# A change to a kernel

A Trainium2 kernel in raw Bass. Each change is traced through the code before it is run; then its result is given, and at the end why.

## The inputs

From the reference program:

~~~python
D_MODEL = 1024
BATCH = 1
SEQ = 1024
DEPTH = 2
CHUNK = 64
N_META = 16
N_A_LAYERS = DEPTH // 2
N_B_LAYERS = DEPTH - N_A_LAYERS
GDN_HEADS = 8
GDN_HEAD_DIM = 128
GDN_WIDTH = GDN_HEADS * GDN_HEAD_DIM
CONV_WIDTH = 4
SB_HEADS = 16
SB_HEAD_DIM = 64
SB_WIDTH = SB_HEADS * SB_HEAD_DIM
SB_BLOCK = 128
D_FF = -(-(8 * D_MODEL) // (3 * 256)) * 256
GDN_IN_COLS = 4 * GDN_WIDTH + 2 * GDN_HEADS
EPS = 1e-6
kernel_name = "yoco_gdn_stickbreaking_hybrid"
_drawn_inputs = setup_inputs
def setup_inputs(seed: int = 0) -> dict:
    key = jax.random.key(seed)
    ks = jax.random.split(key, 20)
    f32 = jnp.float32
    dense = lambda k, shape, fan_in: jax.random.normal(k, shape, f32) * (fan_in ** -0.5)
    gain = lambda k, shape: 1.0 + 0.02 * jax.random.normal(k, shape, f32)
    dt = jnp.exp(jax.random.uniform(ks[5], (N_A_LAYERS, GDN_HEADS), f32, math.log(1e-3), math.log(1e-1)))
    return {
        "x": jax.random.normal(ks[0], (BATCH, SEQ, D_MODEL), f32),
        "meta_tokens": jax.random.normal(ks[1], (N_META, D_MODEL), f32),
        "gdn_norm_g": gain(ks[2], (N_A_LAYERS, D_MODEL)),
        "gdn_w_in": dense(ks[3], (N_A_LAYERS, D_MODEL, GDN_IN_COLS), D_MODEL),
        "gdn_conv_w": dense(ks[4], (N_A_LAYERS, CONV_WIDTH, 3 * GDN_WIDTH), CONV_WIDTH),
        "gdn_a_log": jnp.log(jax.random.uniform(ks[6], (N_A_LAYERS, GDN_HEADS), f32, 1.0, 16.0)),
        "gdn_dt_bias": dt + jnp.log(-jnp.expm1(-dt)),
        "gdn_onorm_g": gain(ks[7], (N_A_LAYERS, GDN_HEAD_DIM)),
        "gdn_w_out": dense(ks[8], (N_A_LAYERS, GDN_WIDTH, D_MODEL), GDN_WIDTH),
        "kv_norm_g": gain(ks[9], (D_MODEL,)),
        "w_kv": dense(ks[10], (D_MODEL, 2 * SB_WIDTH), D_MODEL),
        "sb_norm_g": gain(ks[11], (N_B_LAYERS, D_MODEL)),
        "sb_w_q": dense(ks[12], (N_B_LAYERS, D_MODEL, SB_WIDTH), D_MODEL),
        "sb_w_o": dense(ks[13], (N_B_LAYERS, SB_WIDTH, D_MODEL), SB_WIDTH),
        "ffn_norm_g": gain(ks[14], (DEPTH, D_MODEL)),
        "ffn_w_gate_up": dense(ks[15], (DEPTH, D_MODEL, 2 * D_FF), D_MODEL),
        "ffn_w_down": dense(ks[16], (DEPTH, D_FF, D_MODEL), D_FF),
        "final_norm_g": gain(ks[17], (D_MODEL,)),
    }
def setup_inputs(seed=0):
    import zlib
    import numpy as np
    out = dict(_drawn_inputs(seed))
    spreads = {}
    factors = {'gdn_onorm_g': 4.438,
     'kv_norm_g': 5.395,
     'sb_norm_g': 8.0,
     'ffn_norm_g': 3.021,
     'final_norm_g': 2.872}
    for name, (base, spread) in spreads.items():
        noise = np.random.default_rng([zlib.crc32(name.encode()), seed]).standard_normal(out[name].shape)
        drawn = base * np.exp(spread * noise) if base else spread * noise
        out[name] = __import__('jax').numpy.asarray(drawn.astype(out[name].dtype))
    for name, factor in factors.items():
        out[name] = (out[name] * factor).astype(out[name].dtype)
    return out
~~~

## The kernel

This version passes the check below. Parts that the changes do not touch are left out, as marked.

~~~python
import concourse.bass as bass
from concourse import mybir
from contextlib import ExitStack
F32 = mybir.dt.float32
F32R = mybir.dt.float32r
BF16 = mybir.dt.bfloat16
ALU = mybir.AluOpType
ACT = mybir.ActivationFunctionType
D = 1024
KT = D // 128
SEQ = 1024
META = 16
L = SEQ + META
GH, GD = 8, 128
FF = 2816
EPS = 1e-6
C = 104
# ... lines 18 to 26 left out
ALL_CH = [(0, 348), (348, 346), (694, 346)]
SEQ_CH = [(META, 512), (META + 512, 512)]
SEQ_NCH = [(META + 256 * i, 256) for i in range(4)]
FG = FF // 256
# ... lines 31 to 39 left out
P_IN = Phase(32, 4, ALL_CH, None)
P_GO = Phase(8, 4, ALL_CH, P_IN)
P_F0 = Phase(6 * FG, 6, ALL_CH, P_GO, 4 * FG)
P_KV = Phase(16, 4, ALL_CH, P_F0)
P_Q = Phase(8, 4, SEQ_CH, P_KV)
P_O = Phase(8, 4, SEQ_CH, P_Q)
# ... lines 46 to 83 left out
def trunk(nc, x, meta_tokens, gdn_norm_g, gdn_w_in, gdn_conv_w, gdn_a_log, gdn_dt_bias, gdn_onorm_g,
# ... lines 85 to 92 left out
    w_in = gdn_w_in[0].rearrange("(k p) n -> p k n", p=128)
# ... lines 94 to 100 left out
    with ctx:
        def sem(name):
            return ctx.enter_context(nc.semaphore(name))
        def keep(name, shape, dt=F32):
            return ctx.enter_context(nc.sbuf_tensor(name, shape, dt))
        hT = keep("hT", [128, KT, L])
        ident = keep("ident", [128, 128])
        ones = keep("ones", [128, 128])
        identb = keep("identb", [128, 128], BF16)
        maskb = keep("maskb", [128, 128], BF16)
        pvec = keep("pvec", [128, 121 + 24])
        epsc = keep("epsc", [128, 4])
        CONV, GN, ON, KVN, SBN, FN, FIN = 0, 96, 104, 105, 113, 121, 137
        with ExitStack() as a:
            def over_x(name, shape, dt=F32):
                return a.enter_context(nc.sbuf_tensor(name, shape, dt))
            with ExitStack() as b:
# ... lines 118 to 131 stand in the diff
                gts = b.enter_context(nc.sbuf_tensor("gts", [C, NC, 8], F32))
                gT = b.enter_context(nc.sbuf_tensor("gT", [8 * NC, C], F32))
            with ExitStack() as b:
                raw45 = [b.enter_context(nc.sbuf_tensor(f"raw{s}", [128, D], F32)) for s in (4, 5)]
            WL45 = [over_x(f"WL{s}", [128, D], F32R) for s in (4, 5)]
            WH45 = [over_x(f"WH{s}", [128, D], F32R) for s in (4, 5)]
            gact = over_x("gact", [128, L])
            aact = over_x("aact", [128, L])
            AH = over_x("AH", [128, 2, L], F32R)
            AL = over_x("AL", [128, 2, L], F32R)
# ... lines 142 to 147 left out
        with ExitStack() as a:
            def att_x(name, shape, dt=F32):
                return a.enter_context(nc.sbuf_tensor(name, shape, dt))
# ... lines 151 to 166 left out
        with ExitStack() as a:
            def head_only(name, shape):
                return a.enter_context(nc.sbuf_tensor(name, shape, F32))
# ... lines 170 to 178 left out
        XL = keep("XL", [128, KT, L], F32R)
        with ExitStack() as a:
            rs = a.enter_context(nc.sbuf_tensor("rs", [128, L], F32))
            sqa = a.enter_context(nc.sbuf_tensor("sqa", [128, L], F32))
            sqt = a.enter_context(nc.sbuf_tensor("sqt", [128, 512], F32))
        with ExitStack() as a:
            def gdn_const(name, shape, dt=F32):
                return a.enter_context(nc.sbuf_tensor(name, shape, dt))
            tri = gdn_const("tri", [C, C])
            negm = gdn_const("negm", [C, C])
# ... lines 189 to 197 stand in the diff
            def key_query(tag):
                with ExitStack() as b:
                    kr = [b.enter_context(nc.sbuf_tensor(f"kraw{tag}{i}", [128, L], F32)) for i in range(2)]
                return (kr, [att(f"KL{tag}{i}", [128, L], F32R) for i in range(2)],
                        [att(f"KH{tag}{i}", [128, L], F32R) for i in range(2)],
# ... lines 203 to 219 left out
        with ExitStack() as a:
            def core(name, shape, dt=F32):
                return a.enter_context(nc.sbuf_tensor(name, shape, dt))
# ... lines 223 to 254 left out
        WH = [keep(f"WH{s}", [128, D], F32R) for s in range(4)] + WH45
        YH = keep("YH", [128, KT, L], F32R)
        YL = keep("YL", [128, KT, L], F32R)
        PS = ctx.enter_context(nc.psum_tensor("PS", [128, 8, 512], F32))
        raw_in = [sem(f"raw_in{s}") for s in range(6)]
        w_gain, w_hi, w_lo, mm_chunk, taken, d_mm, d_add = (sem(n) for n in (
            "w_gain", "w_hi", "w_lo", "mm_chunk", "taken", "d_mm", "d_add"))
        y_hi, y_lo, sq_r, acc_r, ss_r, ssln, r_r = (sem(n) for n in (
            "y_hi", "y_lo", "sq_r", "acc_r", "ss_r", "ssln", "r_r"))
        c_dt = sem("c_dt")
# ... lines 265 to 270 stand in the diff
        ob = sem("ob")
        stored = [sem("stored0"), sem("stored1")]
        gate_r, silu_g, gate_2, act_a, act_h, act_l = (sem(n) for n in (
# ... lines 274 to 283 stand in the diff
                  "sq m0 lt qk sm2").split():
            cs[n] = [sem(f"c_{n}{g}") for g in range(2)]
        c_load, c_loadv, c_gb, c_gs, c_gate, c_s0, x_hi, x_lo = (sem(n) for n in (
            "c_load", "c_loadv", "c_gb", "c_gs", "c_gate", "c_s0", "x_hi", "x_lo"))
        def by_head(t):
            return t.rearrange("p (h j) -> p h j", h=HG)
        t_load = [sem("t_load0"), sem("t_load1")]
        (t_vload, t_hi, t_lo, t_dv, t_zero, t_z, t_kp, t_p, t_tr, t_ca, t_pv, t_ot, t_oh, t_ol) = (
            sem(f"t_{n}") for n in "vload hi lo dv zero z kp p tr ca pv ot oh ol".split())
# ... lines 293 to 295 left out
        qraw, bias = [qraw0, qraw1], [bias0, bias1]
# ... lines 297 to 308 left out
        def weights_of(ph, j):
            w = {P_GO: w_go, P_KV: w_kvv, P_Q: w_q, P_O: w_o}[ph]
            return w[:, :, ds(j * 128, 128)]
        def slot3(t):
            return t[:, :].rearrange("p (k n) -> p k n", k=KT)
        TILES = [(0, META, 8)] + [(META + 128 * t, 128, t) for t in range(8)]
        IN_JOBS = [(h, s) for h in range(GH) for s in range(3)] + [(h, 3) for h in range(GH)]
        QKV = 3 * GH
        GO_ORDER = [(0, 0), (0, 1), (1, 0), (1, 1), (0, 2), (1, 2)] + [(l, ch) for l in range(2, 8) for ch in range(3)]
# ... lines 318 to 348 stand in the diff
                    sp.dma_start(s_g.rearrange("c h j -> (c h) j"), gT[:, :]).then_inc(c_gs, 16)
                if j == 30:
                    for b in range(2):
                        sp.wait_ge(stored[b], 8 * QKV)
# ... lines 353 to 355 left out
                    sp.dma_start(gBc[:, :, :], s_g[0:1].broadcast_to([128, 8, C])).then_inc(c_gb, 16)
            for b in range(2):
                sp.wait_ge(stored[b], 16 * 16)
            sp.wait_ge(mm_chunk, P_GO.mm0)
# ... lines 360 to 364 left out
            for c in range(1, NC):
# ... lines 366 to 368 left out
                sp.dma_start(gBc[:, :, :], s_g[c:c + 1].broadcast_to([128, 8, C])).then_inc(c_gb, 16)
# ... lines 370 to 454 left out
            sp.wait_ge(mm_chunk, P_O.mm0)
# ... lines 456 to 469 left out
            sp.dma_start(gB[:, :], final_norm_g.rearrange("(a n) -> a n", a=1).broadcast_to([128, D])).then_inc(c_dt, 16)
            for t in range(QB):
                sp.wait_ge(x_cpv, 9 + t + 1)
# ... lines 473 to 478 left out
        def _(pool):
            pool.memset(ones[:, :], 1.0).then_inc(cst, 1)
            pool.memset(ident[:, :], 0.0).then_inc(cst, 1)
            pool.memset(negm[:, :], 0.0).then_inc(cst, 1)
            pool.memset(tri[:, :], 1.0).then_inc(cst, 1)
            pool.memset(lvl[:, :, :], 1.0).then_inc(cst, 1)
            pool.memset(maskb[:, :], NEG).then_inc(cst, 1)
# ... lines 486 to 492 stand in the diff
                               pattern=[[-1, 128]], channel_multiplier=1).then_inc(cst2, 1)
            pool.affine_select(out=tri[:, :], in_=tri[:, :], compare_op=ALU.is_ge, fill=0.0, base=0,
                               pattern=[[1, C]], channel_multiplier=-1).then_inc(cst2, 1)
            pool.affine_select(out=negm[:, :], in_=negm[:, :], compare_op=ALU.is_ge, fill=NEG, base=0,
                               pattern=[[1, C]], channel_multiplier=-1).then_inc(cst2, 1)
            pool.affine_select(out=maskb[:, :], in_=maskb[:, :], compare_op=ALU.is_ge, fill=0.0, base=0,
                               pattern=[[1, 128]], channel_multiplier=-1).then_inc(cst2, 1)
            n = 5
            for v in range(LEVELS):
                b = 1 << v
                for col0, cnt, w in level_blocks(b):
                    if w <= b:
                        pool.memset(lvl[:, v, col0:C], 0.0).then_inc(cst2, 1)
# ... lines 506 to 508 left out
                    pool.affine_select(out=view, in_=view, compare_op=ALU.is_ge, fill=0.0, base=-col0,
                                       pattern=[[-2 * b, cnt], [0, w]], channel_multiplier=1).then_inc(cst2, 1)
                    pool.wait_ge(cst2, n + 1)
                    pool.affine_select(out=view, in_=view, compare_op=ALU.is_ge, fill=0.0, base=col0 + b - 1,
                                       pattern=[[2 * b, cnt], [0, w]], channel_multiplier=-1).then_inc(cst2, 1)
                    pool.wait_ge(cst2, n + 2)
                    pool.memset(view[:, :, 0:b], 0.0).then_inc(cst2, 1)
# ... lines 516 to 527 stand in the diff
                    pool.wait_ge(cs["ss"][g], h)
                src = Xqk[:, :, :].rearrange("p (w h) j -> p w h j", w=2)[:, :, HG * g:HG * g + HG, :]
                pool.tensor_tensor(sq[g][:, :, :].rearrange("p w (h j) -> p w h j", h=HG), src, src,
                                   ALU.mult).then_inc(cs["sq"][g], 1)
            for j, (h, s) in enumerate(IN_JOBS):
# ... lines 533 to 538 left out
            pool.wait_ge(mm_chunk, P_GO.mm0)
            for g in range(2):
                pool.memset(S[g][:, :], 0.0).then_inc(c_s0, 1)
            def mask(c, k, g):
# ... lines 543 to 548 left out
                pool.tensor_tensor(by_head(LT[g][:, (k - 1) % LTB, :]), by_head(NT[c % 2][g][:, :]),
                                   lvl[:, k, :].unsqueeze(1).broadcast_to([C, HG, C]), ALU.mult).then_inc(cs["lt"][g], 1)
            def first_mask(h, g):
# ... lines 552 to 554 left out
                pool.tensor_tensor(by_head(U[h % 2][g][:, :]), by_head(NT[h % 2][g][:, :]),
                                   lvl[:, 0, :].unsqueeze(1).broadcast_to([C, HG, C]), ALU.mult).then_inc(cs["m0"][g], 1)
# ... lines 557 to 661 left out
            pool.wait_ge(mm_chunk, P_O.mm0)
# ... lines 663 to 670 left out
            def result(j):
                pool.wait_ge(t_ot, 4 * (j + 1))
                pool.tensor_copy(XH[:, j, META:L], oT[:, :]).then_inc(t_oh, 1)
                pool.wait_ge(t_oh, j + 1)
                pool.tensor_tensor(XL[:, j, META:L], oT[:, :], XH[:, j, META:L].bitcast(F32), ALU.subtract).then_inc(t_ol, 1)
# ... lines 676 to 685 left out
        def _(act):
            def hi(s, count):
                act.wait_ge(raw_in[s], count)
                act.activation(WH[s][:, :], raw[s][:, :], ACT.Copy).then_inc(w_hi, 1)
            def hi_scaled(s, count):
                act.wait_ge(w_gain, count)
                act.activation(WH[s][:, :], raw[s][:, :], ACT.Copy).then_inc(w_hi, 1)
            def rsqrt(dst, sums, i):
                act.wait_ge(ss_r, i + 1)
# ... lines 695 to 720 stand in the diff
                if j < QKV:
                    act.wait_ge(conv, 4 * (j + 1))
                else:
                    act.wait_ge(taken, TAKEN0[P_IN] + 3 * (j + 1))
                if j > 1:
                    act.wait_ge(stored[b], 16 * (j // 2))
                act.activation(obuf[:, b, :], cac[:, :], ACT.Silu).then_inc(ob, 1)
                if j + 4 < len(IN_JOBS):
                    hi_scaled(j % 4, j + 5)
            def norms(h, g):
                act.wait_ge(cs["ss"][g], h + 1)
                if g or h:
                    act.wait_ge(cs["kn"][1 - g], h + g)
                b0 = 4 if g and h else 6
# ... lines 735 to 741 stand in the diff
            act.activation(t80[1][:, :, :], t80[1][:, :, :], ACT.Exp, scale=-1.0).then_inc(sml, 1)
            act.activation(t80[2][:, :, :], ab[:, :, 8:16], ACT.Exp, scale=-1.0).then_inc(sml, 1)
# ... lines 744 to 754 stand in the diff
                    norms(0, j // 2 - 14)
            act.preload_act_table_set(LOG_EXP)
            def decays(h, g):
# ... lines 758 to 762 left out
                act.activation(by_head(EG[g][:, :]), gBc[:, HG * g:HG * g + HG, :], ACT.Exp)
                act.activation(egl[:, h % 3, HG * g:HG * g + HG].unsqueeze(2), gBc[:, HG * g:HG * g + HG, C - 1:C],
                               ACT.Exp).then_inc(cs["eg"][g], 1)
            def masked(h, g):
                act.wait_ge(cs["dm"][g], h + 1)
                act.activation(kdx[g][:, :], kdx[g][:, :], ACT.Exp).then_inc(cs["dec"][g], 1)
                act.activation(dec[g][:, :], dec[g][:, :], ACT.Exp).then_inc(cs["dec"][g], 1)
            def values(h, g):
# ... lines 771 to 773 left out
                act.activation(V[h % 2][g][:, :], PS[0:C, 7, :], ACT.Copy).then_inc(cs["vt"][g], 1)
            def copy_x(c, v, g):
                act.wait_ge(cs["x"][g], 6 * c + v + 1)
                act.activation(Xs[g][:, :], PS[0:C, 2 * g, 0:GW], ACT.Copy).then_inc(cs["xc"][g], 1)
            def copy_t(c, v, g):
                act.wait_ge(cs["ut"][g], 6 * c + v + 2)
                act.activation(T[g][:, :], PS[0:C, 2 * g, 0:GW], ACT.Copy).then_inc(cs["tc"][g], 1)
            def result(t, g):
# ... lines 782 to 785 left out
                act.activation(osq[g][:, :], PS[:, 4 + g + 2 * (t == NC - 1), 0:GW], ACT.Square).then_inc(cs["oc"][g], 1)
                act.activation(o[g][:, :], PS[:, 4 + g + 2 * (t == NC - 1), 0:GW], ACT.Copy).then_inc(cs["oc"][g], 1)
# ... lines 788 to 916 left out
            def split_keys(j, b):
                kr, _, KH, QS = keys_of(j)
# ... lines 919 to 978 left out
            def result(ch):
                act.wait_ge(t_ot, 4 * PAIRS - 2 * ch)
                act.wait_ge(t_lo, 4 * PAIRS)
                act.activation(XH[:, PAIRS - 1, META + 512 * ch:META + 512 * ch + 512], oT[:, 512 * ch:512 * ch + 512],
                               ACT.Copy).then_inc(t_oh, 1)
# ... lines 984 to 989 left out
            for t in range(QB):
                b = OUT_BANK[t]
                act.wait_ge(x_tr, 20 + t + 1)
                if t >= 4:
                    act.wait_ge(o_out[t % 4], 16)
                act.activation(fo[:, t % 4, :], PSf[:, 512 * b:512 * b + D], ACT.Square, accum_out=fsq[:, t:t + 1]).then_inc(sq_r, 1)
                act.wait_ge(sq_r, SQ_END + t + 1)
                act.activation(fsq[:, t:t + 1], fsq[:, t:t + 1], ACT.Ln, bias=epsc[:, 0:1], scale=1.0 / D).then_inc(ssln, 1)
                act.wait_ge(ssln, R_END + t + 1)
                act.activation(fsq[:, t:t + 1], fsq[:, t:t + 1], ACT.Exp, scale=-0.5).then_inc(r_r, 1)
        @block.vector
        def _(dve):
            def lo(s, count):
                dve.wait_ge(w_hi, count)
                dve.tensor_tensor(WL[s][:, :], raw[s][:, :], WH[s][:, :].bitcast(F32), ALU.subtract).then_inc(w_lo, 1)
            def gain(s, col, count):
# ... lines 1006 to 1047 stand in the diff
                if s == 3:
# ... lines 1049 to 1063 stand in the diff
                            y = dve.tensor_scalar(cac[:, :], cin[:, 0:L], w, None, ALU.mult)
                        else:
                            dve.wait_ge(conv, 4 * j + i)
                            y = dve.scalar_tensor_tensor(cac[:, :], cin[:, i:i + L], w, cac[:, :], ALU.mult, ALU.add)
                        y.then_inc(conv, 1)
                if j + 3 < len(IN_JOBS):
                    lo((j + 3) % 4, j + 4)
                if j + 4 < len(IN_JOBS):
                    gain(j % 4, GN, 16 * (j // 4 + 2))
            def unit(h, g):
# ... lines 1074 to 1076 left out
                    dve.wait_ge(cs["tr"][g], h)
                    dve.wait_ge(cs["qk"][g], 2 * h)
                dve.tensor_tensor(KQ[g][:, :, 0, :], Xqk[:, 8 + HG * g:8 + HG * g + HG, :], by_head(rr[:, 1, :]), ALU.mult)
                dve.scalar_tensor_tensor(KQ[g][:, :, 1, :], Xqk[:, HG * g:HG * g + HG, :], GD ** -0.5, by_head(rr[:, 0, :]),
# ... lines 1081 to 1086 stand in the diff
            dve.wait_ge(c_dt, 32)
            dve.wait_ge(ab_cp, 4)
# ... lines 1089 to 1095 stand in the diff
            dve.tensor_tensor(t80[0][:, :, :], t80[0][:, :, :], t80[1][:, :, :], ALU.add).then_inc(sml, 1)
            dve.tensor_scalar(t80[2][:, :, :], t80[2][:, :, :], 1.0, None, ALU.add).then_inc(sml, 1)
            dve.wait_ge(sml, 9)
            dve.scalar_tensor_tensor(gts[:, :, :], t80[0][:, :, :], -1.0, alog[:, :].unsqueeze(1).broadcast_to([C, NC, 8]),
                                     ALU.mult, ALU.mult).then_inc(sml, 1)
# ... lines 1101 to 1107 stand in the diff
            dve.wait_ge(sml, SMALL)
            dve.wait_ge(mm_chunk, P_GO.mm0)
            def differences(h, g):
                dve.wait_ge(c_gb, 16 * (h + 1))
# ... lines 1112 to 1114 left out
                for i in range(HG):
                    dve.scalar_tensor_tensor(dec[g][:, i * C:(i + 1) * C], gBc[0:C, HG * g + i, :],
                                             sm[:, h, HG * g + i:HG * g + i + 1], negm[:, :], ALU.subtract, ALU.add)
                dve.tensor_tensor(kdx[g][:, :].unsqueeze(2), gBc[0:C, HG * g:HG * g + HG, C - 1:C],
                                  sm[:, h, HG * g:HG * g + HG].unsqueeze(2), ALU.subtract).then_inc(cs["dm"][g], 1)
            def scores(h, g):
# ... lines 1121 to 1132 left out
                dve.tensor_tensor(attn[p][g][:, :].rearrange("p (b h j) -> p b h j", b=2, h=2),
                                  PS[0:C, b0:b0 + 2, 0:GW].rearrange("p b (h w j) -> p b h w j", h=2, w=2)[:, :, :, 1, :],
                                  dec[g][:, :].rearrange("p (b h j) -> p b h j", b=2, h=2), ALU.mult).then_inc(cs["att"][g], 1)
# ... lines 1136 to 1168 left out
                dve.tensor_tensor(o[g][:, :], o[g][:, :], ro[g][:, :], ALU.mult).then_inc(cs["on"][g], 1)
# ... lines 1170 to 1173 left out
            def low(ch, g):
                t0, n = ALL_CH[ch]
                dve.wait_ge(x_hi, 2 * ch + g + 1)
                dve.tensor_tensor(XL[:, HG * g:HG * g + HG, t0:t0 + n], onx[:, HG * g:HG * g + HG, t0:t0 + n],
                                  XH[:, HG * g:HG * g + HG, t0:t0 + n].bitcast(F32), ALU.subtract).then_inc(x_lo, 1)
# ... lines 1179 to 1228 left out
            def residual(ph, col, yc):
# ... lines 1230 to 1233 left out
                def add(l, ch):
# ... lines 1235 to 1262 left out
            def ffn(ph, layer):
# ... lines 1264 to 1287 left out
                def add(g, u, banks=banks):
# ... lines 1289 to 1379 left out
            def outputs(j, ch):
# ... lines 1381 to 1385 left out
                for w, (q0, q1) in enumerate(((0, 96), (96, 128))):
                    v = bias[j % 2][:, w, 4 * ch:4 * ch + 4].unsqueeze(2).broadcast_to([128, 4, q1 - q0])
                    dve.tensor_tensor(dst[:, :, q0:q1], src[:, :, q0:q1], v, ALU.add).then_inc(t_ot, 1)
# ... lines 1389 to 1395 left out
            for ch in (1, 0):
# ... lines 1397 to 1399 left out
                dve.tensor_tensor(XL[:, PAIRS - 1, cols], oT[:, 512 * ch:512 * ch + 512], XH[:, PAIRS - 1, cols].bitcast(F32),
                                  ALU.subtract).then_inc(t_ol, 1)
# ... lines 1402 to 1406 left out
        def _(pe):
            def chunk(s, bank, t0, n, hi=YH, low=YL, late=None):
                for k in range(KT):
                    if late and k == KT - 1:
                        pe.wait_ge(*late)
                    wh, wl = WH[s][:, 128 * k:128 * k + 128], WL[s][:, 128 * k:128 * k + 128]
                    xh, xl = hi[:, k, t0:t0 + n], low[:, k, t0:t0 + n]
                    pe.matmul(PS[:, bank, 0:n], wl, xh, start=(k == 0), stop=False)
# ... lines 1415 to 1459 stand in the diff
                    pe.wait_ge(taken, TAKEN0[P_IN] + 3 * j + ch - 5)
                    chunk(j % 4, 3 * (j % 2) + ch, t0, n)
            def key_sums(h, g):
                b0 = 4 if g and h else 6
# ... lines 1464 to 1469 left out
                    pe.wait_ge(cs["oc"][1], 2 * h - 2)
                elif g == 1 and h:
                    pe.wait_ge(cs["att"][1], h)
                elif g == 1:
# ... lines 1474 to 1492 stand in the diff
            def hd(t, h, w=C):
                return t[:, h * w:(h + 1) * w]
            def key_products(h, g):
                b0 = 4 if g else 6
# ... lines 1497 to 1718 left out
            def scores(U):
                j, u = divmod(U, NU)
                h, i = UNITS[u]
                _, KL, KH, QS = keys_of(j)
# ... lines 1723 to 1728 left out
                c0 = 0
                while c0 < n:
# ... lines 1731 to 1738 left out
                    c0 = c1
# ... lines 1740 to 1767 left out
            def weigh(U):
# ... lines 1769 to 1771 left out
                bank, c0 = 6 + i // 4, 128 * (i % 4)
# ... lines 1773 to 1871 left out
~~~

## The check

Each version is built for the chip and then run in the instruction-level simulator with its race detector on. The run must end, and the outputs must be finite and agree with the reference within bounds. A version can fail by a data race, a semaphore race, a deadlock, NaN or inf, wrong values, a read of memory that it has not written, or a refusal by the build. The simulator fills memory that was never written with NaN and refuses most reads of bytes that still belong to an earlier tile.

## Change 1, to the kernel above

~~~diff
--- before.py
+++ after.py
@@ -118,14 +118,14 @@
                 xin = b.enter_context(nc.sbuf_tensor("xin", [128, 9, D], F32))
                 prow = b.enter_context(nc.sbuf_tensor("prow", [128, 128], F32))
                 prow2 = b.enter_context(nc.sbuf_tensor("prow2", [24, 128], F32))
-                sqx = b.enter_context(nc.sbuf_tensor("sqx", [128, 2, KT, 128], F32))
+                sqx = b.enter_context(nc.sbuf_tensor("sqx", [128, D], F32))
             with ExitStack() as b:
                 b.enter_context(nc.sbuf_tensor("xpad", [128, KT, L], F32))
                 obuf = b.enter_context(nc.sbuf_tensor("obuf", [128, 2, L], F32))
                 cin = b.enter_context(nc.sbuf_tensor("cin", [128, L + 3], F32))
                 cac = b.enter_context(nc.sbuf_tensor("cac", [128, L], F32))
                 rsA = b.enter_context(nc.sbuf_tensor("rsA", [128, L], F32))
-                abT = b.enter_context(nc.sbuf_tensor("abT", [16, L], F32))
+                abT = b.enter_context(nc.sbuf_tensor("abT", [128, L], F32))
                 alog = b.enter_context(nc.sbuf_tensor("alog", [C, 8], F32))
                 dtb = b.enter_context(nc.sbuf_tensor("dtb", [C, 8], F32))
                 t80 = [b.enter_context(nc.sbuf_tensor(f"t80_{i}", [C, NC, 8], F32)) for i in range(3)]
@@ -189,9 +189,10 @@
             lvl = gdn_const("lvl", [C, LEVELS, C])
             ab = gdn_const("ab", [C, NC, 16])
             sm = gdn_const("sm", [C, NC, 40])
-            wab = gdn_const("wab", [128, KT, 16])
-            wabH = gdn_const("wabH", [128, KT, 16], F32R)
-            wabL = gdn_const("wabL", [128, KT, 16], F32R)
+            wab = gdn_const("wab", [128, KT, 32])
+            rcol = gdn_const("rcol", [128, 16])
+            rdiag = gdn_const("rdiag", [128, 2, 128])
+            pick = gdn_const("pick", [128, 16])
         with ExitStack() as a:
             def att(name, shape, dt=F32):
                 return a.enter_context(nc.sbuf_tensor(name, shape, dt))
@@ -265,6 +266,7 @@
         x_in = [sem(f"x_in{i}") for i in range(3)]
         p_in, cst, cst2, x_tr, x_cpa, x_cpv, p_cp = (sem(n) for n in (
             "p_in", "cst", "cst2", "x_tr", "x_cpa", "x_cpv", "p_cp"))
+        y_lp, x_ss, x_rc, x_dg, x_rb, x_r = (sem(n) for n in ("y_lp", "x_ss", "x_rc", "x_dg", "x_rb", "x_r"))
         ab_in, ab_h, ab_l, ab_mm, ab_cp, sml = (sem(n) for n in (
             "ab_in", "ab_h", "ab_l", "ab_mm", "ab_cp", "sml"))
         conv = sem("conv")
@@ -274,10 +276,10 @@
             "gate_r", "silu_g", "gate_2", "act_a", "act_h", "act_l"))
         o_out = [sem(f"o_out{i}") for i in range(4)]
         block = ctx.enter_context(nc.Block())
-        SQ0 = {"x": 0, P_GO: 9, P_F0: 33, P_O: 36}
+        SQ0 = {P_GO: 0, P_F0: 24, P_O: 27}
         ACC0 = {P_GO: 0, P_F0: 21, P_O: 30}
-        R0 = {"x": 0, P_GO: 9, P_F0: 12, P_O: 15}
-        SQ_END, R_END = 52, 17
+        R0 = {P_GO: 0, P_F0: 3, P_O: 6}
+        SQ_END, R_END = 43, 8
         Y0 = {"x": 0, P_GO: 9, P_F0: 19, P_O: 22}
         cs = {}
         for n in ("ss kk tr x xu ut ks up op sp oss rn eg dec vt xc tc oc orn dm kn nt att u1 u kd r us snew on "
@@ -318,31 +320,28 @@
         PLACE = {P_GO: {lc: i for i, lc in enumerate(GO_ORDER)},
                  P_O: {(l, ch): 2 * l + ch for l in range(8) for ch in range(2)}}
         X_GROUP = [0, 0, 0, 0, 1, 1, 1, 2, 2]
+        ON_POOL = (2, 4, 6, 8)
+        OPENED = {(0, 0): 1, (1, 0): 2, (0, 1): 3, (1, 1): 4, (0, 2): 5, (1, 2): 6}
+        Y_NEED = [(3, 1), (4, 3), (5, 4)]
         @block.sync
         def _(sp):
             def in_weight(j):
                 h, s = IN_JOBS[j]
                 sp.dma_start(slot3(raw[j % 4]), w_in[:, :, h * 128 + s * D:h * 128 + s * D + 128]).then_inc(raw_in[j % 4], 16)
-            sp.dma_start(prow[0:96, :], gdn_conv_w[0].rearrange("w (t p) -> (w t) p", p=128)).then_inc(p_in, 16)
-            for col, v in ((GN, gdn_norm_g[0]), (KVN, kv_norm_g), (SBN, sb_norm_g[0])):
-                sp.dma_start(prow[col:col + 8, :], v.rearrange("(t p) -> t p", p=128)).then_inc(p_in, 16)
-            sp.dma_start(prow[ON:ON + 1, :], gdn_onorm_g).then_inc(p_in, 16)
-            sp.dma_start(prow2[0:16, :], ffn_norm_g.rearrange("l (t p) -> (l t) p", p=128)).then_inc(p_in, 16)
-            sp.dma_start(prow2[16:24, :], final_norm_g.rearrange("(t p) -> t p", p=128)).then_inc(p_in, 16)
             xv = x[0].rearrange("(t p) n -> p t n", p=128)
             sp.dma_start(xin[0:META, 8, :], meta_tokens).then_inc(x_in[0], 16)
             sp.dma_start(xin[:, 0:3, :], xv[:, 0:3]).then_inc(x_in[0], 16)
             in_weight(0)
-            sp.dma_start(wab[:, :, :], w_in[:, :, 4 * D:4 * D + 16]).then_inc(ab_in, 16)
             sp.dma_start(xin[:, 3:6, :], xv[:, 3:6]).then_inc(x_in[1], 16)
             in_weight(1)
             sp.dma_start(xin[:, 6:8, :], xv[:, 6:8]).then_inc(x_in[2], 16)
             in_weight(2)
             in_weight(3)
+            sp.dma_start(wab[:, :, 0:16], w_in[:, :, 4 * D:4 * D + 16]).then_inc(ab_in, 16)
             sp.dma_start(alog[:, :], gdn_a_log[0:1, :].broadcast_to([C, 8])).then_inc(c_dt, 16)
             sp.dma_start(dtb[:, :], gdn_dt_bias[0:1, :].broadcast_to([C, 8])).then_inc(c_dt, 16)
             for j in range(4, 4 * GH):
-                sp.wait_ge(mm_chunk, 3 * (j - 3))
+                sp.wait_ge(mm_chunk, OPENED[j - 4, 2] if j < 6 else 3 * (j - 3))
                 in_weight(j)
                 if j == 12:
                     sp.wait_ge(sml, SMALL)
@@ -486,7 +485,9 @@
             pool.memset(identb[:, :], 0.0).then_inc(cst, 1)
             pool.memset(epsc[:, 0:1], EPS).then_inc(cst, 1)
             pool.memset(epsc[:, 1:2], 1.0).then_inc(cst, 1)
-            pool.wait_ge(cst, 9)
+            pool.memset(rcol[:, :], 0.0).then_inc(cst, 1)
+            pool.memset(wab[:, :, 16:32], 0.0).then_inc(cst, 1)
+            pool.wait_ge(cst, 11)
             pool.affine_select(out=ident[:, :], in_=ident[:, :], compare_op=ALU.not_equal, fill=1.0, base=0,
                                pattern=[[-1, 128]], channel_multiplier=1).then_inc(cst2, 1)
             pool.affine_select(out=identb[:, :], in_=identb[:, :], compare_op=ALU.not_equal, fill=1.0, base=0,
@@ -516,12 +517,11 @@
                     n += 3
             assert n == CONSTS, n
             pool.wait_ge(cst2, n)
-            for i, (t0, n, _) in enumerate(TILES):
-                pool.wait_ge(x_cpa, i + 1)
-                pool.wait_ge(x_cpv, i + 1)
-                if i >= 2:
-                    pool.wait_ge(ss_r, i - 1)
-                pool.tensor_tensor(sqx[:, i % 2, :, 0:n], hT[:, :, t0:t0 + n], hT[:, :, t0:t0 + n], ALU.mult).then_inc(sq_r, 1)
+            for i in ON_POOL:
+                t0, n, _ = TILES[i]
+                pool.wait_ge(y_hi, i + 1)
+                pool.tensor_tensor(YL[:, :, t0:t0 + n], hT[:, :, t0:t0 + n], YH[:, :, t0:t0 + n].bitcast(F32),
+                                   ALU.subtract).then_inc(y_lp, 1)
             def squares(h, g):
                 pool.wait_ge(c_load, 16 * (h + 1))
                 if h:
@@ -695,26 +695,40 @@
                 act.activation(dst, sums, ACT.Ln, bias=epsc[:, 0:1], scale=1.0 / D).then_inc(ssln, 1)
                 act.wait_ge(ssln, i + 1)
                 act.activation(dst, dst, ACT.Exp, scale=-0.5).then_inc(r_r, 1)
+            act.dma_start(prow[0:96, :], gdn_conv_w[0].rearrange("w (t p) -> (w t) p", p=128)).then_inc(p_in, 16)
+            for col, v in ((GN, gdn_norm_g[0]), (KVN, kv_norm_g), (SBN, sb_norm_g[0])):
+                act.dma_start(prow[col:col + 8, :], v.rearrange("(t p) -> t p", p=128)).then_inc(p_in, 16)
+            act.dma_start(prow[ON:ON + 1, :], gdn_onorm_g).then_inc(p_in, 16)
+            act.dma_start(prow2[0:16, :], ffn_norm_g.rearrange("l (t p) -> (l t) p", p=128)).then_inc(p_in, 16)
+            act.dma_start(prow2[16:24, :], final_norm_g.rearrange("(t p) -> t p", p=128)).then_inc(p_in, 16)
             act.preload_act_table_set(LOG_EXP)
-            act.wait_ge(cst, 9)
+            act.wait_ge(cst, 11)
             for i, (t0, n, _) in enumerate(TILES):
-                act.wait_ge(x_tr, 2 * i + 3)
-                act.activation(hT[:, 0:4, t0:t0 + n], PS[:, 2 * (i % 3), :].rearrange("p (k n) -> p k n", k=4)[:, :, 0:n],
+                act.wait_ge(x_tr, 2 * i + (1 if i < 2 else 3))
+                act.activation(hT[:, 0:4, t0:t0 + n], PS[:, 4 + 2 * (i % 2), :].rearrange("p (k n) -> p k n", k=4)[:, :, 0:n],
                                ACT.Copy).then_inc(x_cpa, 1)
+                if i == 3:
+                    hi_scaled(0, 1)
                 act.wait_ge(x_cpa, i + 1)
                 act.wait_ge(x_cpv, i + 1)
                 act.activation(YH[:, :, t0:t0 + n], hT[:, :, t0:t0 + n], ACT.Copy).then_inc(y_hi, 1)
+                if i == 5:
+                    hi_scaled(1, 2)
+            for i, (t0, n, t) in enumerate(TILES):
                 if i:
-                    u0, un, _ = TILES[i - 1]
-                    rsqrt(rsA[:, u0:u0 + un], PS[:, 6 + (i - 1) % 2, 0:un], i - 1)
-                if i == 3:
-                    hi_scaled(0, 1)
-                if i == 6:
-                    hi_scaled(1, 2)
-            rsqrt(rsA[:, t0:t0 + n], PS[:, 6, 0:n], 8)
-            act.wait_ge(ab_h, 1)
-            act.activation(wabH[:, :, :], wab[:, :, :], ACT.Copy).then_inc(ab_h, 1)
+                    act.wait_ge(x_ss, i)
+                act.activation(sqx[0:n, :], xin[0:n, t, :], ACT.Square, accum_out=rcol[0:n, i:i + 1]).then_inc(x_ss, 1)
+            act.wait_ge(x_ss, 9)
+            act.activation(rcol[:, 0:9], rcol[:, 0:9], ACT.Ln, bias=epsc[:, 0:1], scale=1.0 / D).then_inc(x_rc, 1)
+            act.wait_ge(x_rc, 1)
+            act.activation(rcol[:, 0:9], rcol[:, 0:9], ACT.Exp, scale=-0.5).then_inc(x_rc, 1)
             hi_scaled(2, 3)
+            act.wait_ge(x_rb, 4)
+            act.activation(rsA[:, META:META + 512], PS[:, 6, :], ACT.Copy).then_inc(x_r, 1)
+            act.wait_ge(x_rb, 8)
+            act.activation(rsA[:, META + 512:L], PS[:, 7, :], ACT.Copy).then_inc(x_r, 1)
+            act.wait_ge(x_rb, 9)
+            act.activation(rsA[:, 0:META], PS[:, 6, 0:META], ACT.Copy).then_inc(x_r, 1)
             hi_scaled(3, 4)
             def in_job(j):
                 b = j % 2
@@ -735,7 +749,8 @@
                 act.activation(rr[:, :, :], PS[:, b0:b0 + 2, 0:GW], ACT.Ln, bias=epsc[:, 0:1]).then_inc(cs["rn"][g], 1)
                 act.wait_ge(cs["rn"][g], 2 * h + 1)
                 act.activation(rr[:, :, :], rr[:, :, :], ACT.Exp, scale=-0.5).then_inc(cs["rn"][g], 1)
-            in_job(0)
+            for j in range(4):
+                in_job(j)
             act.preload_act_table_set(LOG_EXP)
             act.wait_ge(c_dt, 32)
             act.wait_ge(sml, 2)
@@ -744,11 +759,12 @@
             act.activation(alog[:, :], alog[:, :], ACT.Exp).then_inc(sml, 1)
             act.wait_ge(sml, 5)
             act.activation(t80[1][:, :, :], t80[1][:, :, :], ACT.Ln, bias=epsc[0:C, 1:2]).then_inc(sml, 1)
-            in_job(1)
+            in_job(4)
+            in_job(5)
             act.wait_ge(sml, 13)
             act.activation(sm[:, :, 0:8], PS[0:C, 7, 0:8 * NC].rearrange("p (c h) -> p c h", h=8), ACT.Copy).then_inc(sml, 1)
             act.activation(gT[:, :], PS[0:8 * NC, 6, 0:C], ACT.Copy).then_inc(sml, 1)
-            for j in range(2, len(IN_JOBS)):
+            for j in range(6, len(IN_JOBS)):
                 in_job(j)
                 if j in (28, 30):
                     act.preload_act_table_set(LOG_EXP)
@@ -1006,42 +1022,56 @@
                 dve.wait_ge(raw_in[s], count)
                 dve.tensor_tensor(slot3(raw[s]), slot3(raw[s]), pvec[:, col:col + KT].unsqueeze(2).broadcast_to([128, KT, 128]),
                                   ALU.mult).then_inc(w_gain, 1)
-            dve.wait_ge(x_tr, 2)
-            dve.tensor_copy(pvec[:, 0:121], PS[:, 6, 0:121]).then_inc(p_cp, 1)
-            dve.tensor_copy(pvec[:, 121:145], PS[:, 7, 0:24]).then_inc(p_cp, 1)
-            dve.wait_ge(p_cp, 2)
             def low(i):
                 t0, n, _ = TILES[i]
                 dve.wait_ge(y_hi, i + 1)
                 dve.tensor_tensor(YL[:, :, t0:t0 + n], hT[:, :, t0:t0 + n], YH[:, :, t0:t0 + n].bitcast(F32),
                                   ALU.subtract).then_inc(y_lo, 1)
             for i, (t0, n, _) in enumerate(TILES):
-                dve.wait_ge(x_tr, 2 * i + 4)
+                dve.wait_ge(x_tr, 2 * i + (2 if i < 2 else 4))
                 dve.tensor_copy(hT[:, 4:8, t0:t0 + n],
-                                PS[:, 2 * (i % 3) + 1, :].rearrange("p (k n) -> p k n", k=4)[:, :, 0:n]).then_inc(x_cpv, 1)
-                if i:
-                    low(i - 1)
+                                PS[:, 5 + 2 * (i % 2), :].rearrange("p (k n) -> p k n", k=4)[:, :, 0:n]).then_inc(x_cpv, 1)
+                if i == 1:
+                    dve.wait_ge(x_tr, 6)
+                    dve.tensor_copy(pvec[:, 0:121], PS[:, 0, 0:121]).then_inc(p_cp, 1)
+                    dve.tensor_copy(pvec[:, 121:145], PS[:, 1, 0:24]).then_inc(p_cp, 1)
+                    dve.wait_ge(p_cp, 2)
+                if i == 2:
+                    gain(0, GN, 16)
+                if i not in ON_POOL:
+                    low(i)
                 if i == 3:
-                    gain(0, GN, 16)
+                    lo(0, 1)
+                if i == 4:
+                    gain(1, GN, 16)
                 if i == 5:
-                    lo(0, 1)
-                if i == 6:
-                    gain(1, GN, 16)
-            low(8)
+                    lo(1, 2)
+                if i == 7:
+                    gain(2, GN, 16)
+            dve.sem_inc(y_lo, len(ON_POOL))
+            dve.tensor_tensor(pick[:, :], ident[:, 0:16], ident[:, 32:48], ALU.add).then_inc(p_cp, 1)
+            dve.wait_ge(p_cp, 3)
+            dve.tensor_tensor(pick[:, :], pick[:, :], ident[:, 64:80], ALU.add).then_inc(p_cp, 1)
             dve.wait_ge(ab_in, 16)
-            dve.tensor_tensor(wab[:, :, :], wab[:, :, :], pvec[:, GN:GN + KT].unsqueeze(2).broadcast_to([128, KT, 16]),
+            dve.tensor_tensor(wab[:, :, 0:16], wab[:, :, 0:16], pvec[:, GN:GN + KT].unsqueeze(2).broadcast_to([128, KT, 16]),
                               ALU.mult).then_inc(ab_h, 1)
-            lo(1, 2)
-            dve.wait_ge(ab_h, 2)
-            dve.tensor_tensor(wabL[:, :, :], wab[:, :, :], wabH[:, :, :].bitcast(F32), ALU.subtract).then_inc(ab_l, 1)
-            gain(2, GN, 16)
+            dve.wait_ge(p_cp, 4)
+            dve.tensor_tensor(pick[:, :], pick[:, :], ident[:, 96:112], ALU.add).then_inc(p_cp, 1)
             gain(3, GN, 16)
+            for i in (1, 2, 3, 4, 5, 6, 7, 8, 0):
+                b = i % 2
+                dve.wait_ge(x_rc, 2)
+                if 2 < i:
+                    dve.wait_ge(x_rb, i - 2)
+                if i == 0:
+                    dve.wait_ge(x_rb, 8)
+                dve.tensor_scalar(rdiag[:, b, :], ident[:, :], rcol[:, i:i + 1], None, ALU.mult).then_inc(x_dg, 1)
+            dve.memset(cin[:, 0:3], 0.0).then_inc(p_cp, 1)
             lo(2, 3)
-            dve.memset(cin[:, 0:3], 0.0).then_inc(p_cp, 1)
-            for ch, (t0, n) in enumerate(ALL_CH):
+            def decay_rows(ch):
+                t0, n = ALL_CH[ch]
                 dve.wait_ge(ab_mm, ch + 1)
-                dve.wait_ge(r_r, 9)
-                dve.tensor_tensor(abT[:, t0:t0 + n], PS[0:16, 3 + ch, 0:n], rsA[0:16, t0:t0 + n], ALU.mult).then_inc(ab_cp, 1)
+                dve.tensor_tensor(abT[:, t0:t0 + n], PS[:, 6 + ch % 2, 0:n], rsA[:, t0:t0 + n], ALU.mult).then_inc(ab_cp, 1)
             def in_job(j):
                 h, s = IN_JOBS[j]
                 dst, o = (cin, 3) if s < 3 else (cac, 0)
@@ -1049,15 +1079,17 @@
                     dve.wait_ge(ob, j)
                 elif j:
                     dve.wait_ge(conv, 4 * j)
+                else:
+                    dve.wait_ge(x_r, 3)
                 for ch, (t0, n) in enumerate(ALL_CH):
-                    dve.wait_ge(mm_chunk, 3 * j + ch + 1)
+                    dve.wait_ge(mm_chunk, OPENED[j, ch] if j < 2 else 3 * j + ch + 1)
                     dve.tensor_tensor(dst[:, o + t0:o + t0 + n], PS[:, 3 * (j % 2) + ch, 0:n], rsA[:, t0:t0 + n],
                                       ALU.mult).then_inc(taken, 1)
                 if s < 3:
                     dve.wait_ge(taken, TAKEN0[P_IN] + 3 * j + 3)
                     if j:
                         dve.wait_ge(ob, j)
-                    dve.wait_ge(p_cp, 3)
+                    dve.wait_ge(p_cp, 6)
                     for i in range(4):
                         w = pvec[:, CONV + 24 * i + 8 * s + h:CONV + 24 * i + 8 * s + h + 1]
                         if i == 0:
@@ -1081,6 +1113,12 @@
                                          ALU.mult, ALU.mult).then_inc(cs["kn"][g], 1)
             dve.sem_inc(taken, TAKEN0[P_IN])
             in_job(0)
+            decay_rows(0)
+            decay_rows(1)
+            in_job(1)
+            in_job(2)
+            decay_rows(2)
+            in_job(3)
             dve.wait_ge(ab_mm, 4)
             dve.tensor_copy(ab[:, :, :], PS[0:C, 6, 0:16 * NC].rearrange("p (c n) -> p c n", n=16)).then_inc(ab_cp, 1)
             a3, b3 = ab[:, :, 0:8], ab[:, :, 8:16]
@@ -1089,7 +1127,7 @@
             dve.tensor_tensor(t80[0][:, :, :], a3, dtb[:, :].unsqueeze(1).broadcast_to([C, NC, 8]), ALU.add).then_inc(sml, 1)
             dve.wait_ge(sml, 1)
             dve.scalar_tensor_tensor(t80[1][:, :, :], t80[0][:, :, :], -1.0, t80[0][:, :, :], ALU.mult, ALU.max).then_inc(sml, 1)
-            in_job(1)
+            in_job(4)
             dve.wait_ge(sml, 6)
             dve.tensor_scalar(t80[0][:, :, :], t80[0][:, :, :], 0.0, None, ALU.max).then_inc(sml, 1)
             dve.wait_ge(sml, 7)
@@ -1101,7 +1139,7 @@
             dve.reciprocal(sm[:, :, 16:24], t80[2][:, :, :]).then_inc(sml, 1)
             dve.wait_ge(sml, 11)
             dve.tensor_scalar(sm[:, :, 8:16], sm[:, :, 16:24], -1.0, None, ALU.mult).then_inc(sml, 1)
-            for j in range(2, len(IN_JOBS)):
+            for j in range(5, len(IN_JOBS)):
                 in_job(j)
                 if j in (28, 30):
                     unit(0, j // 2 - 14)
@@ -1415,45 +1453,70 @@
                     pe.matmul(PS[:, bank, 0:n], wh, xl, start=False, stop=False)
                     m = pe.matmul(PS[:, bank, 0:n], wh, xh, start=False, stop=(k == KT - 1))
                 m.then_inc(mm_chunk, 1)
-            pe.wait_ge(cst2, 1)
-            pe.wait_ge(p_in, 16 * 7)
-            pe.transpose(PS[:, 6, 0:121], prow[0:121, :], ident[0:121, 0:121]).then_inc(x_tr, 1)
-            pe.transpose(PS[:, 7, 0:24], prow2[:, :], ident[0:24, 0:24]).then_inc(x_tr, 1)
-            def sums(i):
-                n = TILES[i][1]
-                pe.wait_ge(sq_r, i + 1)
-                if i >= 2:
-                    pe.wait_ge(ssln, i - 1)
-                for k in range(KT):
-                    m = pe.matmul(PS[:, 6 + i % 2, 0:n], ones[:, :], sqx[:, i % 2, k, 0:n], start=(k == 0), stop=(k == KT - 1))
-                m.then_inc(ss_r, 1)
-            for i, (t0, n, t) in enumerate(TILES):
+            def turn_in(i):
+                t0, n, t = TILES[i]
                 if i in (0, 4, 7):
                     pe.wait_ge(x_in[X_GROUP[i]], 32 if i == 0 else 16)
-                if i >= 3:
-                    pe.wait_ge(x_cpa, i - 2)
-                    pe.wait_ge(x_cpv, i - 2)
+                if i >= 2:
+                    pe.wait_ge(x_cpa, i - 1)
+                    pe.wait_ge(x_cpv, i - 1)
                 for half in range(2):
                     for k in range(4):
                         f = 4 * half + k
-                        m = pe.transpose(PS[:, 2 * (i % 3) + half, 128 * k:128 * k + n], xin[0:n, t, 128 * f:128 * f + 128],
+                        m = pe.transpose(PS[:, 4 + 2 * (i % 2) + half, 128 * k:128 * k + n], xin[0:n, t, 128 * f:128 * f + 128],
                                          ident[0:n, 0:n])
                     m.then_inc(x_tr, 1)
-                if i == 1:
+            def first_chunk(j, ch):
+                t0, n = ALL_CH[ch]
+                pe.wait_ge(w_lo, j + 1)
+                pe.wait_ge(y_lo, Y_NEED[ch][0])
+                pe.wait_ge(y_lp, Y_NEED[ch][1])
+                if j == 0 and ch == 0:
                     pe.wait_ge(p_cp, 2)
-                if i:
-                    sums(i - 1)
-            sums(8)
-            pe.wait_ge(ab_l, 1)
-            pe.wait_ge(y_lo, 9)
-            for ch, (t0, n) in enumerate(ALL_CH):
-                for k in range(KT):
-                    xh, xl = YH[:, k, t0:t0 + n], YL[:, k, t0:t0 + n]
-                    o = PS[0:16, 3 + ch, 0:n]
-                    pe.matmul(o, wabL[:, k, :], xh, start=(k == 0), stop=False)
-                    pe.matmul(o, wabH[:, k, :], xl, start=False, stop=False)
-                    m = pe.matmul(o, wabH[:, k, :], xh, start=False, stop=(k == KT - 1))
+                if j == 1 and ch:
+                    pe.wait_ge(x_cpa, 9)
+                    pe.wait_ge(x_cpv, 9)
+                chunk(j, 3 * j + ch, t0, n)
+            def spread_r(i):
+                n = TILES[i][1]
+                c0 = 128 * ((i - 1) % 4) if i else 0
+                pe.wait_ge(x_dg, i if i else 9)
+                if i == 0:
+                    pe.wait_ge(x_r, 2)
+                pe.matmul(PS[:, 6 if i < 5 else 7, c0:c0 + n], ones[:, :], rdiag[:, i % 2, 0:n], start=True, stop=True).then_inc(x_rb, 1)
+            def decay_products(ch):
+                t0, n = ALL_CH[ch]
+                pe.wait_ge(ab_h, 1)
+                pe.wait_ge(x_r, 3)
+                if ch == 2:
+                    pe.wait_ge(ab_cp, 1)
+                for k in range(2):
+                    for q in range(4):
+                        f = 2 * q + k
+                        m = pe.matmul(PS[32 * q:32 * q + 32, 6 + ch % 2, 0:n], wab[:, f, :], hT[:, f, t0:t0 + n], start=(k == 0),
+                                      stop=(k == 1), tile_position=(0, 32 * q))
                 m.then_inc(ab_mm, 1)
+            pe.wait_ge(cst2, 1)
+            turn_in(0)
+            turn_in(1)
+            pe.wait_ge(p_in, 16 * 7)
+            pe.transpose(PS[:, 0, 0:121], prow[0:121, :], ident[0:121, 0:121]).then_inc(x_tr, 1)
+            pe.transpose(PS[:, 1, 0:24], prow2[:, :], ident[0:24, 0:24]).then_inc(x_tr, 1)
+            turn_in(2)
+            turn_in(3)
+            turn_in(4)
+            turn_in(5)
+            first_chunk(0, 0)
+            turn_in(6)
+            turn_in(7)
+            first_chunk(1, 0)
+            turn_in(8)
+            first_chunk(0, 1)
+            first_chunk(1, 1)
+            first_chunk(0, 2)
+            first_chunk(1, 2)
+            for i in (1, 2, 3, 4, 5, 6, 7, 8, 0):
+                spread_r(i)
             def in_job(j):
                 pe.wait_ge(w_lo, j + 1)
                 for ch, (t0, n) in enumerate(ALL_CH):
@@ -1474,19 +1537,23 @@
                     pe.wait_ge(cs["rn"][0], 1)
                 pe.matmul(PS[:, b0, 0:GW], ones[:, :], sq[g][:, 0, :], start=True, stop=True)
                 pe.matmul(PS[:, b0 + 1, 0:GW], ones[:, :], sq[g][:, 1, :], start=True, stop=True).then_inc(cs["ss"][g], 1)
-            in_job(0)
+            decay_products(0)
+            decay_products(1)
+            in_job(2)
+            decay_products(2)
+            in_job(3)
             pe.wait_ge(ab_cp, 3)
-            pe.wait_ge(ssln, 9)
+            pe.wait_ge(p_cp, 6)
             for c in range(NC):
-                m = pe.transpose(PS[0:C, 6, 16 * c:16 * c + 16], abT[0:16, c * C:(c + 1) * C], ident[0:16, 0:16])
+                m = pe.matmul(PS[0:C, 6, 16 * c:16 * c + 16], abT[:, c * C:(c + 1) * C], pick[:, :], start=True, stop=True)
             m.then_inc(ab_mm, 1)
-            in_job(1)
-            in_job(2)
+            in_job(4)
+            in_job(5)
             pe.wait_ge(cst2, CONSTS)
             pe.wait_ge(sml, 12)
             pe.matmul(PS[0:C, 7, 0:8 * NC], tri[:, :], gts[:, :, :].rearrange("p c h -> p (c h)"), start=True, stop=True)
             pe.matmul(PS[0:8 * NC, 6, 0:C], gts[:, :, :].rearrange("p c h -> p (c h)"), tri[:, :], start=True, stop=True).then_inc(sml, 1)
-            for j in range(3, len(IN_JOBS)):
+            for j in range(6, len(IN_JOBS)):
                 in_job(j)
                 if j in (28, 30):
                     key_sums(0, j // 2 - 14)
~~~

### Trace

1. The hunks, in diff order.
- `sqx` shrinks to `[128, D]`; `abT` grows to 128 partitions.
- `wab` widens to 32 columns; `rcol`, `rdiag`, `pick` are new; `wabH`, `wabL` go.
- Six new semaphores. The `SQ0`, `R0`, `SQ_END`, `R_END` bases drop by 9.
- New tables `ON_POOL`, `OPENED`, `Y_NEED`. SP loses the `prow` loads and takes `OPENED` in `in_weight` waits.
- Pool: two more memsets, `cst` 11; squares replaced by `YL` tiles 2, 4, 6, 8 on `y_lp`.
- ACT: `prow` DMAs, tile copies from banks 4 and 6, row squares into `rcol`, copies of banks 6/7 to `rsA`, reordered `in_job`s.
- DVE: copies from banks 5/7, `pvec` from banks 0/1, `pick`, `rdiag`, `decay_rows`, reordered jobs.
- PE: `turn_in`, `first_chunk`, `spread_r`, `decay_products`, a product with `pick`.

2. Space and overlay. In floats, the first stack is 9216+128+128+1024 = 10496. The second starts with `xpad` 8320, `obuf` to 10400, `cin` to 11443, so it stays the larger. A `[16, L]` tensor already reserves the bytes on all partitions, so `abT` adds none. The constants grow from 384 to 544 floats, 640 bytes; the total cannot be formed.
Does `cin[:, 0:3]` at 10400 hit live `sqx` (9472 to 10496)? The memset follows `dve.wait_ge(x_rc, 2)`, which follows all nine `x_ss`. `obuf` overlies meta rows of `xin` and `prow`; its first write needs `conv` 4, hence `mm_chunk` 5, after every `turn_in`, and ACT's squares were waited for by ACT through `x_ss` 9. Closed.

3. `x_tr`. PE counts: tile 0 gives 1, 2; tile 1 gives 3, 4; the vector rows 5, 6; tile 2 gives 7, 8; tile 8 ends at 20. ACT waits 1, 3, 7, ..., 19; DVE waits 2, 4, 8, ..., 20, and 6 for `pvec`. The end value of 20 agrees with `20 + t + 1` at the output. `p_in` gets 1+3+1+1+1 = 7 DMAs, as waited.

4. PSUM while loading. Tile i uses banks 4/5 (even) or 6/7 (odd) and waits `x_cpa`, `x_cpv` at i-1, which means tile i-2 has been copied. `first_chunk(0, 0)` writes bank 0 after `p_cp` 2, which also frees bank 1. Banks 2 and 3 were unused. `first_chunk(1, 1)` and `(1, 2)` take banks 4 and 5 after both copies reach 9. No bank is shared by two engines at once.

5. `YH`/`YL` coverage. Chunk 0 covers 0 to 348, tiles 0..3: DVE tiles 0, 1, 3 are three, Pool tile 2 one, matching (3, 1). Chunk 1, 348 to 694, tiles 3..6: DVE 0, 1, 3, 5 and Pool 2, 4, 6, matching (4, 3). Chunk 2, tiles 6..8: (5, 4). Each low part waits its `y_hi`, and ACT raised that after both halves of `hT`. Pool touches no PSUM here.

6. Is `dve.sem_inc(y_lo, len(ON_POOL))` safe? `y_lo` is 5 from real lows; the increment makes 9 for later phases. The Trainium skill's PSUM page says sequencer-only instructions such as semaphore ops can fire while a dispatched engine instruction is in flight. So `y_lo >= 5` might be met before `low(7)` has finished.
The increment sits behind `wait_ge(x_tr, 20)`, so only chunks after `turn_in(8)` are exposed. `first_chunk(0, 1)` and `(1, 1)` need `low(5)`; PE has already seen `w_lo` 2, from `lo(1, 2)`, issued on DVE after `low(5)`. `first_chunk(0, 2)` needs `low(7)`; PE has by then waited `x_cpv` 9 in `first_chunk(1, 1)`, and that copy is behind `low(7)` in a queue the tensor engine page calls strict FIFO for VectorE. The bytes are therefore covered. What stays open is whether the detector objects to the mixed increments; both come from one engine.

7. Start-up deadlock. DVE tile 1 waits `x_tr` 6, which PE issues after tiles 0 and 1 with no wait on DVE. `gain(0)` at i=2 feeds `hi_scaled(0, 1)` in ACT's i=3, before `y_hi` 4; DVE's `low(3)` then `lo(0, 1)` follow. `gain(1)` at i=4 feeds ACT's i=5; `lo(1, 2)` follows. PE's `first_chunk(0, 0)` needs `w_lo` 1, `y_lo` 3, `y_lp` 1, all from tiles up to 3, already turned in. `first_chunk(1, 0)` needs `w_lo` 2, from tile 5. No cycle.

8. Norm factors. `rcol` is zeroed before `cst` 11, so rows 16..127 of column 0 give Ln(EPS), finite, and `ident` zeroes them in the 16 columns of `rdiag` that `spread_r(0)` reads. The nine squares read `xin` after PE's load waits, through `x_tr`. `rdiag` slots: i=3 waits `x_rb` 1 (slot 1, user i=1); i=8 waits 6; i=0 waits 8. PE takes `x_dg` 1..8, then 9. Banks: i=1..4 in 6, 5..8 in 7, disjoint columns; `start` clears bits, not data, and nothing accumulates here. ACT copies bank 6 at `x_rb` 4 while PE writes bank 7; i=0 returns to bank 6 after `x_r` 2. Columns of `rsA`: META..META+512, the rest, then 0..META. Complete at `x_r` 3.

9. Decay products. `wab` columns 16..31 are zeroed before `cst2` 1, columns 0..15 scaled at `ab_h`. Each q writes partitions 32q..32q+31 with `tile_position=(0, 32 * q)`, matching the output start. `start` on k=0 clears only that quadrant, so four open groups in one bank are independent per the PSUM page, and different column tiles may share a bank. f=2q+k names all eight k tiles once. `pick[p, j]` is 1 for p = j, 32+j, 64+j, 96+j, so the product sums the four parts; the zero columns give zero. `p_cp`: 2 copies, pick 3, 4, 5, memset 6, with waits at 3, 4, 6. Bank 6 is reused by ch 2 after `ab_cp` 1, and by the product after `ab_cp` 3.

10. Jobs. `OPENED` matches PE's order. DVE job 0 waits 1, 3, 5 and job 1 waits 2, 4, 6; job 2 waits 7. `in_weight(4)` waits 5, `in_weight(5)` 6, `in_weight(6)` 9: the last chunk of the slot's job each time. PE job 2 needs `taken` 1..3 beyond base from DVE job 0 and `w_lo` 3 from `lo(2, 3)`; decay 2 needs `ab_cp` 1, issued right after DVE job 0. PE job 3 needs DVE job 1. DVE then waits `ab_mm` 4, which PE issues after job 3 and `ab_cp` 3. ACT runs jobs 0..3, then the `sml` chain up to 6; DVE job 4 stands before its wait for 6; PE job 5 needs only DVE job 3's `taken` and `w_lo` 6 from DVE job 2. `sml` 13 comes from PE after job 5, and DVE job 5 does not wait for it. No cycle.

11. Bases. `sq_r`, `ss_r`, `ssln`, `r_r` lose nine increments each; 9, 33, 36, 52 become 0, 24, 27, 43 and 9, 12, 15, 17 become 0, 3, 6, 8. `y_hi` and `y_lo` still end at 9. The left-out lines use these tables as far as can be told.

12. Forecast: a pass is the most likely result. The riskiest new access is PE's read of `YL` tile 7 under a `y_lo` wait that `sem_inc` can help meet; `pe.wait_ge(x_cpv, 9)` in `first_chunk(1, 1)` covers the bytes. The remaining doubt is a semaphore-race report on `y_lo`.

Verdict before the run: it passes the check (chance of passing: 73 in 100).

### Result

The version passed the check. It also gave the right result on a Trainium2 chip.

## Why change 1 passed

A near version failed with a data race:

~~~text
RaceCondition: Single-core race (core 0)
READ(WL0) without proper synchronization with prior op WRITE(raw0) that updates raw_in0 to 32, but this READ only waited on raw_in0 >= 16. The prior op is SDMA packets on HWDGE queue of SP (qSPDynamicHW) engines 0,1,2,3,4,5,6,7,8,9,10,11,12,13,14,15 (#11 on engine 0).
Prior Instruction I-64 :  SP DMACopy wait:S[mm_chunk]>=3 out=[dt.float32@raw0_set:[[1024, 128], [128, 8], [1, 128]]] in=[dt.float32@in_gdn_w_in_set+1152:[[4112, 128], [526336, 8], [1, 128]]] queue=qSPDynamicHW mode=Copy oob_is_err=True cce_op=AluOpType.bypass single_packet=False ant_dge_precooked=True  update:S[raw_in0]+=16
[cut]
~~~

From that version to this one:

~~~diff
--- before.py
+++ after.py
@@ -322,4 +322,5 @@
         X_GROUP = [0, 0, 0, 0, 1, 1, 1, 2, 2]
         ON_POOL = (2, 4, 6, 8)
+        OPENED = {(0, 0): 1, (1, 0): 2, (0, 1): 3, (1, 1): 4, (0, 2): 5, (1, 2): 6}
         Y_NEED = [(3, 1), (4, 3), (5, 4)]
         @block.sync
@@ -341,5 +342,5 @@
             sp.dma_start(dtb[:, :], gdn_dt_bias[0:1, :].broadcast_to([C, 8])).then_inc(c_dt, 16)
             for j in range(4, 4 * GH):
-                sp.wait_ge(mm_chunk, 3 * (j - 3))
+                sp.wait_ge(mm_chunk, OPENED[j - 4, 2] if j < 6 else 3 * (j - 3))
                 in_weight(j)
                 if j == 12:
@@ -1068,5 +1069,4 @@
             dve.memset(cin[:, 0:3], 0.0).then_inc(p_cp, 1)
             lo(2, 3)
-            lo(3, 4)
             def decay_rows(ch):
                 t0, n = ALL_CH[ch]
@@ -1083,5 +1083,5 @@
                     dve.wait_ge(x_r, 3)
                 for ch, (t0, n) in enumerate(ALL_CH):
-                    dve.wait_ge(mm_chunk, 3 * j + ch + 1)
+                    dve.wait_ge(mm_chunk, OPENED[j, ch] if j < 2 else 3 * j + ch + 1)
                     dve.tensor_tensor(dst[:, o + t0:o + t0 + n], PS[:, 3 * (j % 2) + ch, 0:n], rsA[:, t0:t0 + n],
                                       ALU.mult).then_inc(taken, 1)
~~~

The easiest place to break is the reuse of a weight slot, because jobs 0 and 1 now interleave. PE calls `first_chunk` in the order (0,0), (1,0), (0,1), (1,1), (0,2), (1,2), and every chunk raises the one `mm_chunk`. Job 0 therefore ends at 5 and job 1 at 6. `sp.wait_ge(mm_chunk, OPENED[j - 4, 2] if j < 6 else 3 * (j - 3))` holds `in_weight(4)` to 5.

The near version waited for `3 * (j - 3)`, which is 3 for j = 4, and its message prints `wait:S[mm_chunk]>=3` on the DMA into `raw0`. Count 3 means (0,1) is done, while (0,2) still reads slot 0. The message sets a read of `WL0` against that write, so the two share bytes; their allocation is left out. The reader is likely the matmul `wl` of chunk (0,2). In the old order, job 0 itself produced counts 1 to 3, which made the same formula safe.

The rule comes from the code: a partial count on a semaphore that one engine's compute raises, like `mm_chunk`, names work only through issue order.

The near version's DVE waits were also stale: chunk 2 of job 0 waited for 3 instead of 5. Its extra `lo(3, 4)` repeated the one in `in_job(0)`, raising `w_lo` twice. The printed part of the message names neither of these two faults.

The trace in hindsight. The forecast was right. Step 10 decided it: "`in_weight(4)` waits 5, `in_weight(5)` 6, `in_weight(6)` 9" recounts correctly, as do the DVE waits 1, 3, 5 and 2, 4, 6. It did not mention that `WL0` shares bytes with `raw0`, which only the message shows. Step 12 ranked `YL` tile 7 as riskiest; the near run points to the slot reuse instead. Step 6 infers completion from a strict FIFO queue, which is a little more than the tensor engine page states. Step 11 rested on left-out lines. The pass settles, for the checker, the open doubt about mixed increments on `y_lo`; the correct chip run proves no order there.

To carry over. When work that raises one shared counter is interleaved, recompute every wait on that counter, including the DMA waits that free a buffer, from the new issue order.
